# A change to a kernel

A Trainium2 kernel in Tile. Each change is traced through the code before it is run; then its result is given, and at the end why.

## The inputs

From the reference program:

~~~python
D_MODEL = 1024
BATCH = 1
SEQ = 256
DEPTH = 2
D_FF = 2816
DEEPNORM_ALPHA = (2.0 * DEPTH) ** 0.25
DEEPNORM_BETA = (8.0 * DEPTH) ** -0.25
LN_EPS = 1e-5
RMS_EPS = 1e-6
CONV_K = 4
GDN_QK_HEADS = 4
GDN_V_HEADS = 8
GDN_DK = 128
GDN_DV = 128
GDN_CHUNK = 64
GDN_QK_W = GDN_QK_HEADS * GDN_DK
GDN_V_W = GDN_V_HEADS * GDN_DV
GDN_CONV_DIM = 2 * GDN_QK_W + GDN_V_W
SSD_D_INNER = D_MODEL
SSD_HEADDIM = 64
SSD_HEADS = SSD_D_INNER // SSD_HEADDIM
SSD_GROUPS = 2
SSD_STATE = 128
SSD_CHUNK = 128
SSD_CONV_DIM = SSD_D_INNER + 2 * SSD_GROUPS * SSD_STATE
HYB_IN = GDN_CONV_DIM + GDN_V_W + 2 * GDN_V_HEADS + SSD_D_INNER + SSD_CONV_DIM + SSD_HEADS
HYB_OUT = GDN_V_W + SSD_D_INNER
NSA_HEADS = 16
NSA_GROUPS = 2
NSA_DK = 64
NSA_DV = 64
ROPE_DIM = NSA_DK // 4
ROPE_THETA = 500000.0
CMP_LEN = 32
CMP_STRIDE = 16
CMP_HIDDEN = 256
SEL_LEN = 64
SEL_TOPK = 8
SEL_LOCAL = 2
FORCE_SCORE = 1e4
WINDOW = 512
Q_BLOCK = 128
kernel_name = 'hybrid_gdn_ssd_nsa_macaron_deepnorm'
~~~

The reference program's inputs, by name, type and shape:

~~~text
x: float32 [1, 256, 1024]
positions: int32 [1, 256]
ln_g: float32 [2, 3, 1024]
ln_b: float32 [2, 3, 1024]
ffn_w_in: float32 [2, 2, 1024, 5632]
ffn_w_out: float32 [2, 2, 2816, 1024]
hyb_w_in: float32 [1, 1024, 5664]
gdn_conv_w: float32 [1, 4, 2048]
gdn_a_log: float32 [1, 8]
gdn_dt_bias: float32 [1, 8]
gdn_norm_w: float32 [1, 128]
ssd_conv_w: float32 [1, 4, 1536]
ssd_conv_b: float32 [1, 1536]
ssd_a_log: float32 [1, 16]
ssd_dt_bias: float32 [1, 16]
ssd_d: float32 [1, 16]
ssd_norm_w: float32 [1, 1024]
hyb_w_out: float32 [1, 2048, 1024]
nsa_w_in: float32 [1, 1024, 1840]
nsa_cmp_pos: float32 [1, 2, 32, 64]
nsa_cmp_w1: float32 [1, 2, 2048, 256]
nsa_cmp_w2: float32 [1, 2, 256, 64]
nsa_w_out: float32 [1, 1024, 1024]
~~~

## The kernel

This version passes the check below. Parts that the changes do not touch are left out, as marked.

~~~python
import math
from contextlib import ExitStack
import numpy as np
import concourse.bass as bass
import concourse.tile as tile
from concourse import mybir
F32 = mybir.dt.float32
F32R = mybir.dt.float32r
I32 = mybir.dt.int32
AF = mybir.ActivationFunctionType
OP = mybir.AluOpType
AX = mybir.AxisListType.X
AX2 = mybir.AxisListType.XY
PSUM = bass.MemoryType.PSUM
P = 128
# ... lines 16 to 22 left out
CAPS = {
    "m4": (M4, "SB"), "x": (2, "SB"),
    "cv": (3, "SB"),
    "ps": (2, bass.MemoryType.PSUM), "mp": (2, bass.MemoryType.PSUM), "acc": (4, bass.MemoryType.PSUM),
}
QUOTAS = {"M": None, "D": None, "F": None, "S": (8, 8), "Z": (4, 4), "L": (4, 4), "G": (6, 6), "P": (5, 5), "Q": (5, 5), "W": (12, 20), "R": (8, 12)}
KEPT = ("L", "G", "F", "R")
SHARE = {"tensor": 1.0}
NSA_SB = (("acc",), ("acc",), ("ps",), ("ps",))
CATCH = 1
ZERO_AT = 8
ORDER = {
}
ENDS = 3
PAD = 500.0
# ... lines 38 to 44 stand in the diff
DEBUG = None
TRACE = None
class Tl:
    def __init__(self, tag, shape, dtype, name, stream, quota, space):
        self.tag, self.shape, self.dtype, self.name = tag, list(shape), dtype, name
        self.stream, self.quota, self.space = stream, quota, space
        self.real = None
        self.acc = []
        self.left = 0
        self.end = 0.0
        self.order = None
        self.user = None
        self.slot_free = None
    def view(self):
# ... lines 59 to 61 left out
        return V(self, (), 0, self.shape[0], np.arange(n, dtype=np.int32).reshape(self.shape[1:]), self.dtype)
class V:
    def __init__(self, t, chain, p0, p1, ids, dtype):
        self.t, self.chain, self.p0, self.p1, self.ids, self.dtype = t, chain, p0, p1, ids, dtype
# ... lines 66 to 68 left out
    def _new(self, step, ids, p0=None, p1=None, dtype=None):
        return V(self.t, self.chain + (step,), self.p0 if p0 is None else p0, self.p1 if p1 is None else p1, ids,
                 dtype or self.dtype)
# ... lines 72 to 76 left out
    def rearrange(self, pat, **sizes):
        def toks(s):
            out, cur = [], None
            for w in s.replace("(", " ( ").replace(")", " ) ").split():
                if w == "(":
                    cur = []
                elif w == ")":
                    out.append(cur)
                    cur = None
                elif cur is None:
                    out.append([w])
                else:
                    cur.append(w)
            return out
        left, right = (toks(s) for s in pat.split("->"))
        assert left[0] == right[0] and len(left[0]) == 1
        dims = {}
        for grp, n in zip(left[1:], self.ids.shape, strict=True):
            known = 1
            free = None
            for w in grp:
                if w in sizes:
                    dims[w] = sizes[w]
                    known *= sizes[w]
                else:
                    assert free is None
                    free = w
            if free is not None:
                dims[free] = n // known
        names = [w for g in left[1:] for w in g]
        x = self.ids.reshape([dims[w] for w in names])
        x = x.transpose([names.index(w) for g in right[1:] for w in g])
        shape = []
        for g in right[1:]:
            n = 1
            for w in g:
                n *= dims[w]
            shape.append(n)
        return self._new(("re", pat, sizes), x.reshape(shape))
    def to_broadcast(self, shape):
        return self._new(("bc", list(shape)), np.broadcast_to(self.ids, shape[1:]))
    def bitcast(self, dt):
        return self._new(("bit", dt), self.ids, dtype=dt)
    def real(self):
        x = self.t.real
        for s in self.chain:
# ... lines 123 to 126 left out
            elif s[0] == "bc":
                x = x.to_broadcast(s[1])
# ... lines 129 to 134 left out
class Plan:
# ... lines 136 to 142 left out
    def __init__(self):
        self.ops = []
        self.tiles = []
        self.base = 0
# ... lines 147 to 150 left out
    def tile(self, tag, shape, dtype, name, stream="", quota=None, space="SB"):
        t = Tl(tag, shape, dtype, name, stream, quota, space)
        self.tiles.append(t)
        return t.view()
    def add(self, eng, fn, args, kw, alts=None):
        op = Op()
        op.eng, op.fn, op.args, op.kw, op.idx = eng, fn, args, kw, len(self.ops)
        op.prio = op.idx + self.base
# ... lines 159 to 207 left out
    def price(self, op, eng, fn, args, kw):
        def n(a):
            return a.ids.size
        ps = lambda a: isinstance(a, V) and a.t.space == bass.MemoryType.PSUM
        if eng == "tensor":
# ... lines 213 to 215 left out
            N, M = r.ids.size, l.ids.size
            if l.dtype == F32R:
                return N / 2.4 + (14.5 if M > 32 else 7)
            if M <= 32:
                return max(130.0, N * 0.42)
            if M <= 64:
                return 62.0 if N <= 32 else max(122.0, N * 0.88)
            return 4 * max(N, M) / 2.4 + 9
        if fn == "dma_start":
            return 60.0 if eng == "sync" else 900.0
        N = n(args[0]) if isinstance(args[0], V) else n(args[1])
        if isinstance(args[1] if len(args) > 1 else None, V):
            N = max(N, n(args[1]))
        ptr = sum(isinstance(kw.get(k), V) for k in ("scale", "bias"))
# ... lines 230 to 256 left out
        return max(250.0, {"tensor_tensor": N * 2.1 + 150, "memset": N * .83 + 36,
                           "affine_select": N * 1.15 + 170}.get(fn, N * 1.7 + 480))
    def latency(self, op, eng, to):
        late = eng == "tensor" and not op.quad and op.args[1].dtype != F32R and op.args[2].ids.size <= P
        return self.LAT[eng][to] + (self.LATE if late and to != "tensor" else 0.0)
    @staticmethod
    def quadrant(op):
        l, r = op.args[1:3]
        return l.p1 - l.p0 <= 64 or (op.fn != "transpose" and l.dtype != F32R and l.ids.size <= 64)
    @staticmethod
    def port(eng, fn, args):
        if eng == "gpsimd":
            return fn in ("tensor_tensor", "tensor_copy", "affine_select") and args[-1] is not OP.pow
# ... lines 270 to 278 left out
    TABLES = {"Exp": "exp", "Silu": "silu", "Sin": "silu"}
    def order(self, caps):
        ops = self.ops
        for op in ops:
# ... lines 283 to 292 left out
            op.dense = op.eng == "tensor" and op.args[1].dtype == F32R and op.args[2].ids.size >= 256
            op.table = self.TABLES.get(getattr(op.args[2], "name", str(op.args[2])) if op.fn == "activation" else "")
        queues = {}
        for t in sorted((t for t in self.tiles if t.order is not None), key=lambda t: t.order):
            queues.setdefault((t.tag, t.stream), []).append(t)
# ... lines 298 to 313 left out
        def pending_before(tag, stream, idx):
            for k, q in queues.items():
                if k[0] == tag and k[1] != stream and k[1] not in KEPT and (stream, k[1]) != ("R", "W") and heads[k] < len(q) and q[heads[k]].order < idx:
# ... lines 317 to 321 left out
        def try_alloc(key):
            q = queues[key]
            while heads[key] < len(q):
# ... lines 325 to 331 left out
                if t.quota is not None:
                    small, big = t.quota
                    lim = small if pending_before(t.tag, t.stream, t.order) else big
# ... lines 335 to 354 left out
        def deps_done(op):
# ... lines 356 to 359 left out
            if op.alloc:
                for t in op.alloc:
                    blocked[(t.tag, t.stream)].setdefault(id(t), []).append(op)
# ... lines 363 to 497 left out
class K:
# ... lines 499 to 507 left out
    def one(self, shape, name, dtype=F32, bufs=1):
        tag = "c_" + name
        self.caps.setdefault(tag, (bufs, "SB"))
        return self.plan.tile(tag, shape, dtype, name, stream="")
    def sm(self, shape, name, bufs=1, dtype=F32):
        n = 1
        for s in shape[1:]:
            n *= s
        if self.arena is None or self.arena[1] + n > 1024:
            self.arena = [self.m4(1024, "arena"), 0]
        t, o = self.arena
        self.arena[1] += n
        v = t[:shape[0], o:o + n]
        if dtype != F32:
            v = v.bitcast(dtype)
        if len(shape) > 2:
            names = "abcdef"[:len(shape) - 1]
            v = v.rearrange(f"p ({' '.join(names)}) -> p {' '.join(names)}", **dict(zip(names, shape[1:])))
        return v
    def m4(self, n, name, stream="M", dtype=F32):
        quota = QUOTAS[stream]
        return self.plan.tile("m4", [P, 1024], dtype, name, stream=stream, quota=quota)[:, :n]
# ... lines 530 to 532 left out
    def bank(self, tag):
        return self.plan.tile(tag, [P, 512], F32, tag, stream=self.strand if tag in STRANDS else "", space=bass.MemoryType.PSUM)
    def consts(self):
        nc = self.nc
        self.ones = self.one([P, P], "ones")
        nc.gpsimd.memset(self.ones, 1.0)
        def sel(name, op, cm, cj):
            m = self.one([P, P], name)
            nc.gpsimd.affine_select(m, self.ones, pattern=[[cj, P]], compare_op=op, fill=0.0, base=0,
                                    channel_multiplier=cm)
# ... lines 543 to 545 left out
        self.ident = sel("ident", OP.is_equal, 1, -1)
        self.m_le = sel("m_le", OP.is_ge, -1, 1)
        self.m_lt = sel("m_lt", OP.is_gt, -1, 1)
        self.m_gt = sel("m_gt", OP.is_gt, 1, -1)
        self.m_gtr = self.one([P, P], "m_gtr", F32R)
# ... lines 551 to 553 left out
    def copy(self, out, in_):
        self.plan.add("scalar", "activation", (out, in_, AF.Copy), {}, alts=[("vector", "tensor_copy", (out, in_), {})])
# ... lines 556 to 570 left out
        for dst, src in srcs:
# ... lines 572 to 623 left out
        V = self.nc.vector
# ... lines 625 to 637 left out
    def wide(self, w_in, c0, forms, gout, then, far):
        nc, V = self.nc, self.nc.vector
# ... lines 640 to 653 left out
        def add(out, a, b, op=OP.add):
# ... lines 655 to 716 left out
        gh, gl = gout
# ... lines 718 to 736 left out
    def transpose_half(self, x, b, h, q, scale=None, c0=None):
        nc = self.nc
        c0 = q * 512 if c0 is None else c0
        pt = self.bank("mp")
        for j in range(4):
            nc.tensor.transpose(pt[:, j * P:(j + 1) * P], h[:, c0 + j * P:c0 + (j + 1) * P], self.ident)
        src = pt.rearrange("p (k t) -> p k t", k=4)
        if len(x) > 3:
            nc.scalar.activation(x[3][q][:, b], src, AF.Copy)
        if scale is not None:
            hi, lo = (x[e][:, q * 4:q * 4 + 4, b, :] for e in range(2))
            self.plan.add("scalar", "activation", (hi, src, AF.Copy), dict(scale=scale),
                          alts=[("vector", "tensor_scalar", (hi, src, scale, None, OP.mult), {})])
            self.nc.vector.scalar_tensor_tensor(lo, src, scale, hi.bitcast(F32), OP.mult, OP.subtract)
# ... lines 751 to 757 left out
        ps = self.bank("ps")
# ... lines 759 to 764 left out
    def add_two(self, out, ps):
        self.nc.scalar.activation(out, ps[:, T:], AF.Copy)
# ... lines 767 to 826 left out
    def layer_norm(self, b, acc, s, gb, x, last):
        nc, V = self.nc, self.nc.vector
# ... lines 829 to 832 left out
        for c in range(2):
            cs = slice(c * 512, (c + 1) * 512)
# ... lines 835 to 837 left out
        for n, ps in enumerate(acc[b][2:]):
            cs = slice(*cuts[1 + n])
# ... lines 840 to 846 left out
        def rest():
            for c, (c0, c1) in enumerate(cuts):
                cs = slice(c0, c1)
                V.scalar_tensor_tensor(t[:, cs], t[:, cs], mv[:, 0:1], g[:, cs], OP.subtract, OP.mult)
# ... lines 851 to 862 left out
    def scale_h(self, b):
        for c in range(2):
            s = slice(c * 512, (c + 1) * 512)
            self.nc.scalar.activation(self.ah[b][:, s], self.ah[b][:, s], AF.Copy, scale=ALPHA)
    def out_terms(self, acc, terms, first, last, then):
        n = len(terms)
        def go(b, f, c):
            st, w = terms[f]
            cs = slice(c * 512, (c + 1) * 512)
# ... lines 872 to 885 left out
    def first_steps(self, x, w_in, gtiles, gts):
# ... lines 887 to 905 left out
        for b in range(2):
# ... lines 907 to 909 left out
            pt = self.bank("mp")
            for f in range(4):
                nc.tensor.transpose(pt[:, f * P:(f + 1) * P], sg[:, f * P:(f + 1) * P], self.ident)
# ... lines 913 to 916 left out
    def ffn(self, l, j, x, then, last=False):
# ... lines 918 to 920 left out
        acc = self.accs()
# ... lines 922 to 924 left out
        def gtiles(f):
            if f // 2 not in pairs:
                pairs[f // 2] = self.m4(1024, "g", "G", F32R).rearrange("p (a t) -> p a t", a=4)
# ... lines 928 to 930 left out
        def out_mm(b, f, g, wo, cols=range(2)):
            for c in cols:
                cs = slice(c * 512, (c + 1) * 512)
                bs = slice(b * P, (b + 1) * P)
# ... lines 935 to 941 left out
        else:
# ... lines 943 to 945 left out
            for b in range(2):
                for s in range(NT):
# ... lines 948 to 952 left out
                    pt = self.bank("mp")
                    for e in range(2):
                        nc.tensor.transpose(pt[:, e * P:(e + 1) * P], sg[:, e * P:(e + 1) * P], self.ident)
# ... lines 956 to 991 left out
        def seven(n):
            f0 = 2 * steps + 4 * n
            gout = [self.m4(1024, name, "G", F32R).rearrange("p (f t) -> p f t", f=4) for name in ("gh", "gl")]
# ... lines 995 to 1000 left out
        for name in TURNS:
            if name == "S":
# ... lines 1003 to 1007 left out
            elif name == "M":
# ... lines 1009 to 1023 left out
        for n in range(2 if last else 0):
            acc[1].append(self.bank("mp")[:, :256])
            cs = slice(512 + n * 256, 768 + n * 256)
# ... lines 1027 to 1038 left out
    def level_masks(self):
        nc = self.nc
        lm = self.sm([P, 2, 32], "lm")
        for lev in (4, 5):
            n = 1 << lev
            nb = 32 // n
            for c in range(2):
                v = lm[c * 64:(c + 1) * 64, lev - 4, :].rearrange("p (j i) -> p j i", i=n)
                o = self.ones[c * 64:(c + 1) * 64, :32].rearrange("p (j i) -> p j i", i=n)
                nc.gpsimd.affine_select(v, o, pattern=[[-2 * n, nb], [0, n]], compare_op=OP.is_ge, fill=0.0,
                                        base=-n, channel_multiplier=1)
                nc.gpsimd.affine_select(v, v, pattern=[[2 * n, nb], [0, n]], compare_op=OP.is_ge, fill=0.0,
                                        base=2 * n - 1, channel_multiplier=-1)
        hm = self.sm([P, 2], "hm")
        nc.vector.tensor_reduce(hm, self.ident.rearrange("p (q a c) -> p a q c", a=2, c=16), AX2, OP.add)
        return lm, hm
    def conv_tile(self, ps, cw, off, n, c, bias, dst, two):
# ... lines 1056 to 1060 left out
        else:
            nc.scalar.activation(src, ps[:, :T], AF.Copy)
        if bias is None:
            nc.scalar.activation(cv, src, AF.Copy, scale=w(3))
        else:
            nc.scalar.activation(cv, src, AF.Identity, scale=w(3), bias=bias)
        for d in (1, 2, 3):
            nc.vector.scalar_tensor_tensor(cv[:, d:], src[:, :T - d], w(3 - d), cv[:, d:], OP.mult, OP.add)
        nc.scalar.activation(dst, cv, AF.Silu)
    def sigmoid(self, dst, src):
        V = self.nc.vector
        V.tensor_scalar(dst, src, -1.0, 87.0, OP.mult, OP.min)
# ... lines 1073 to 1090 stand in the diff
            for c in range(2):
                ps = self.bank("ps")
                self.proj_tok(x, b, ws[c], ps)
                self.nc.scalar.activation(zs[b][:, c * 512:(c + 1) * 512], ps, AF.Silu)
    def z_gate_steps(self, x, w_in, c0, zs, gated):
        for c in range(2):
            w = self.tok_weights(w_in, c0 + c * 512, 512)
            for b in range(2):
                ps = self.bank("ps")
                for k in range(KD):
                    self.mm3(ps, self.xb(x, b, k), w[k], k == 0, k == KD - 1)
                    yield
                z = zs[b][:, c * 512:(c + 1) * 512]
                self.nc.scalar.activation(z, ps, AF.Copy)
                self.nc.scalar.activation(z, z, AF.Silu)
            gated.append(c)
    def hybrid(self, x, then):
        self.arena = None
        nc, i = self.nc, self.i
        V = nc.vector
# ... lines 1111 to 1120 left out
        pt = self.bank("mp")
        nc.tensor.transpose(pt[:, :125], cwr[:125, :], self.ident[:125, :125])
# ... lines 1123 to 1138 left out
        ps = self.bank("ps")[:32, :T]
# ... lines 1140 to 1142 left out
        self.copy(smT, ps)
        pt = self.bank("mp")
        for b in range(2):
            nc.tensor.transpose(pt[:, b * 32:(b + 1) * 32], smT[:, b * P:(b + 1) * P], self.ident[:32, :32])
        sm = self.sm([P, 2, 32], "smg")
        self.copy(sm, H3(pt[:, :64], 2))
        beta = self.sm([P, 2, 8], "beta")
        self.sigmoid(beta, sm[:, :, 0:8])
        with _Gate(self.plan, len(self.plan.ops) - 3):
            nc.scalar.activation(rate, rate, AF.Exp)
        xs = self.sm([P, 2, 24], "xs")
        V.tensor_tensor(xs, sm[:, :, 8:32], dtb[:, None, :].to_broadcast([P, 2, 24]), OP.add)
        sp = self.sm([P, 2, 24], "sp")
        t1 = self.sm([P, 2, 24], "spt1")
        t2 = self.sm([P, 2, 24], "spt2")
        V.scalar_tensor_tensor(t1, xs, -1.0, xs, OP.mult, OP.max)
        nc.scalar.activation(t1, t1, AF.Exp, scale=-1.0)
        V.tensor_scalar(t2, t1, 2.0, None, OP.add)
        V.reciprocal(t2, t2)
        V.tensor_tensor(t1, t1, t2, OP.mult)
        V.tensor_tensor(t2, t1, t1, OP.mult)
        V.tensor_scalar(sp, t2, 2.0 / 19, 2.0 / 17, OP.mult, OP.add)
        for n in (15, 13, 11, 9, 7, 5, 3, 1):
            V.tensor_tensor(sp, sp, t2, OP.mult)
            V.tensor_scalar(sp, sp, 2.0 / n, None, OP.add)
        V.tensor_tensor(sp, sp, t1, OP.mult)
# ... lines 1169 to 1178 stand in the diff
            nc.tensor.matmul(pg[:, n * 48:(n + 1) * 48], m, gf, start=True, stop=True)
        E = self.sm([P, 3, 2, 24], "E")
        nc.scalar.activation(E.rearrange("p a b h -> p (a b h)"), pg[:, :144], AF.Exp)
        eg, ek = E[:, 0], E[:, 1]
        kT = H3(self.m4(1024, "kT"), 4)
        qT = H3(self.m4(1024, "qT"), 4)
        def gdn_conv(dests, banks=("ps", "ps")):
            for n in range(0, len(dests), 2):
                w = self.unit_cols(w_in, dests[n][0] * P, 256)
                for e in range(2):
                    c, dst = dests[n + e]
                    ps = self.bank(banks[e])
                    yield from self.proj_steps(x, w[e], ps[:, :T])
                    self.conv_tile(ps, cw, 0, 16, c, None, dst, False)
        for _ in gdn_conv([(4 + n, kT[:, n, :]) for n in range(4)] + [(n, qT[:, n, :]) for n in range(4)], ("ps", "acc")):
            pass
        pn = self.bank("mp")[:64, :T]
# ... lines 1196 to 1203 left out
        self.copy(snT, pn)
        pn = self.bank("mp")
        for b in range(2):
            nc.tensor.transpose(pn[:, b * 64:(b + 1) * 64], snT[:, b * P:(b + 1) * P], self.ident[:64, :64])
# ... lines 1208 to 1214 left out
        nc.gpsimd.tensor_tensor(fl(rn), fl(ss), self.mhalf.to_broadcast([P, 16]), OP.pow)
        rkinv = self.sm([P, 2, 4], "rkinv")
        V.tensor_tensor(rkinv, ss[:, :, 0, :], rn[:, :, 0, :], OP.mult)
        rk2 = self.sm([P, 2, 4], "rk2")
        V.tensor_tensor(rk2, rn[:, :, 0, :], rn[:, :, 0, :], OP.mult)
        rq = self.sm([P, 2, 4], "rq")
        V.tensor_scalar(rq, rn[:, :, 1, :], 128.0 ** -0.5, None, OP.mult)
        bp = self.sm([P, 2, 8], "bp")
        for b in range(2):
            V.tensor_tensor(two(bp[:, b, :]), two(beta[:, b, :]), rk2[:, b, :, None].to_broadcast([P, 4, 2]), OP.mult)
        bcT = xT = snw = None
        oT, blk, vts = [None, None], [], [None, None]
        over, turned, gated = [], [], []
        def delta():
# ... lines 1229 to 1235 stand in the diff
                    nc.tensor.matmul(pq[:, h * P:(h + 1) * P], kT[:, h, tb], qT[:, h, tb], start=True, stop=True)
                kq = self.m4(1024, "kq")
                km, qm = H3(kq[:, :512], 4), H3(kq[:, 512:], 4)
                V.tensor_tensor(km, H3(pk, 4), self.m_lt[:, None, :].to_broadcast([P, 4, P]), OP.mult)
                V.tensor_tensor(qm, H3(pq, 4), self.m_le[:, None, :].to_broadcast([P, 4, P]), OP.mult)
                AT = H3(self.m4(1024, f"AT{b}"), 8)
                yield
                for h in range(8):
                    V.scalar_tensor_tensor(AT[:, h, :], DT[:, h, :], bp[:, b, h:h + 1], km[:, h // 2, :], OP.mult, OP.mult)
                d4 = DT.rearrange("p (h r) t -> p h r t", r=2)
                V.tensor_tensor(d4, d4, qm[:, :, None, :].to_broadcast([P, 4, 2, P]), OP.mult)
                blk.append(dict(attnT=DT, AT=AT))
            QS = [slice(32 * Q, 32 * Q + 32) for Q in range(4)]
# ... lines 1249 to 1254 left out
            nc.gpsimd.affine_select(W, W, pattern=[[1, 16], [-1, 16]], compare_op=OP.not_equal, fill=1.0, base=0,
                                    channel_multiplier=0)
            for b in range(2):
                yield
                for Q in range(4):
                    self.copy(z5(Z)[QS[Q], :, :, b, :].rearrange("p r a h -> p h a r"),
# ... lines 1261 to 1264 left out
            for j in range(15):
                u = tmp[:, j + 1:, :j + 1]
                V.tensor_tensor(u, Ab[:, j + 1:, j, None].to_broadcast([P, 15 - j, j + 1]),
                                W[:, j, None, :j + 1].to_broadcast([P, 15 - j, j + 1]), OP.mult)
                V.tensor_tensor(W[:, j + 1:, :j + 1], W[:, j + 1:, :j + 1], u, OP.subtract)
# ... lines 1270 to 1280 left out
            CP = [slice(0, 64), slice(64, 128)]
            for b, Y in enumerate(Ys):
                for Q in range(4):
                    self.copy(Y[QS[Q], :, QS[Q]].rearrange("p h (a r) -> p h a r", a=2),
                              z5(Zt)[QS[Q], :, :, b, :].rearrange("p r a h -> p h a r"))
                for q in range(2):
                    yield
                    pt = self.bank("acc")
                    for h in range(4):
                        nc.tensor.transpose(pt[:, h * P:(h + 1) * P], Y[:, q * 4 + h, :], self.ident)
                    for cp in CP:
                        self.copy(X[cp, b * 8 + q * 4:b * 8 + q * 4 + 4, :], H3(pt, 4)[cp, :, cp])
# ... lines 1293 to 1295 left out
            for lev in (4, 5):
# ... lines 1297 to 1305 left out
                V.tensor_tensor(half(Tt, 0), packed(pT), m[:, None].to_broadcast([P, 16, nb, n]), OP.mult)
# ... lines 1307 to 1313 left out
                for b, Y in enumerate(Ys):
                    for cp in CP:
                        y = half(Y[cp, :, cp], 1)
                        V.tensor_tensor(y, y, packed(pY[cp, b * 256:(b + 1) * 256]), OP.subtract)
                V.tensor_tensor(half(X, 0), half(X, 0), packed(pX), OP.subtract)
# ... lines 1319 to 1322 left out
            for b in range(2):
# ... lines 1324 to 1326 left out
                self.copy(Tt[64:128, b * 8:b * 8 + 8], H3(pT[b], 8)[64:128])
            yield
            pY = [self.bank("acc") for b in range(2)]
            for b, Y in enumerate(Ys):
# ... lines 1331 to 1333 left out
                V.tensor_tensor(Y[0:64, :, 64:128], Y[0:64, :, 64:128], H3(pY[b], 8)[0:64], OP.subtract)
            kx = self.m4(1024, "kx")
            for n, r in enumerate((kT, qT)):
# ... lines 1337 to 1339 left out
                self.copy(kx[:, n * 512:(n + 1) * 512], pt)
# ... lines 1341 to 1346 left out
            for b, d in enumerate(blk):
                tb = slice(b * P, (b + 1) * P)
# ... lines 1349 to 1365 left out
                for q in range(2):
# ... lines 1367 to 1370 left out
                    if b == 0:
                        V.tensor_tensor(vx[:, q * 4:q * 4 + 4, :], H3(ps, 4),
                                        bk[:, q * 4:q * 4 + 4, None].to_broadcast([P, 4, P]), OP.mult)
                    V.tensor_tensor(vn[:, q * 4:q * 4 + 4, :], H3(ps, 4),
                                    bp[:, b, q * 4:q * 4 + 4, None].to_broadcast([P, 4, P]), OP.mult)
                d['vn'] = vn
            oT[0] = self.new_x()
            for b, d in enumerate(blk):
                tb = slice(b * P, (b + 1) * P)
                attnT, vn = d['attnT'], d['vn']
                o = H3(self.m4(1024, f"o{b}"), 8)
                for q in range(2):
                    qs = slice(q * 4, q * 4 + 4)
                    if b == 1:
# ... lines 1385 to 1389 left out
                        V.tensor_tensor(o[:, qs, :], H3(ps, 4), eg[:, 1, qs, None].to_broadcast([P, 4, P]), OP.mult)
# ... lines 1391 to 1396 left out
                    else:
                        self.copy(o[:, qs, :], H3(ps, 4))
# ... lines 1399 to 1402 left out
                V.tensor_reduce(so[:, 0, :], sq, AX, OP.add)
                rqb = self.sm([P, 8], "rqb", bufs=2)
                V.tensor_copy(two(rqb), rq[:, b, :, None].to_broadcast([P, 4, 2]))
# ... lines 1406 to 1408 left out
                nc.gpsimd.tensor_tensor(so[:, 3, :], so[:, 2, :], self.mhalf.to_broadcast([P, 8]), OP.pow)
# ... lines 1410 to 1417 left out
        def space():
# ... lines 1419 to 1421 left out
            for b, d in enumerate(blk):
                tb = slice(b * P, (b + 1) * P)
                vt = H3(self.m4(1024, f"vt{b}"), 8)
                for q in range(2):
                    yield
                    pt = self.bank("mp")
                    for h in range(4):
                        nc.tensor.transpose(pt[:, h * P:(h + 1) * P], vT[q][:, h, tb], self.ident)
                    V.tensor_tensor(vt[:, q * 4:q * 4 + 4, :].rearrange("p (h r) t -> p h r t", r=2),
                                    pt.rearrange("p (h r t) -> p h r t", h=2, r=2),
                                    rkinv[:, b, q * 2:q * 2 + 2, None, None].to_broadcast([P, 2, 2, P]), OP.mult)
                vts[b] = vt
            snw = self.m4(1024, "snw", "S")
            with self.late():
                nc.sync.dma_start(snw, i['ssd_norm_w'].partition_broadcast(P).rearrange("p a d -> p (a d)"))
            bcT = H3(self.m4(1024, "bcT", "S"), 4)
            xT = [H3(self.m4(1024, f"xT{n}", "S"), 4) for n in range(2)]
            dests = [(8 + n, bcT[:, n, :]) for n in (0, 2, 1, 3)] + [(n, xT[n // 4][:, n % 4, :]) for n in range(8)]
            for n in range(0, 12, 2):
                ws = [self.unit_cols(w_in, 4112 + dests[n][0] * P, 256)] if n > 2 else []
                for e in range(2):
                    c, dst = dests[n + e]
# ... lines 1444 to 1446 left out
                    self.conv_tile(ps, cw, 64, 12, c, cw[:, 112 + c:113 + c], dst, True)
# ... lines 1448 to 1451 left out
        def space2():
# ... lines 1453 to 1455 left out
            for q in range(2):
                while len(over) <= q:
                    yield 'wait'
                cols = slice(q * 512, (q + 1) * 512)
                hs = slice(8 + q * 8, 16 + q * 8)
                xds, ys = (self.m4(1024, f"{n}{q}", "S").rearrange("p (b c) -> p b c", b=2) for n in ("xdt", "y"))
                for b in range(2):
                    tb = slice(b * P, (b + 1) * P)
                    xdt, y = xds[:, b], ys[:, b]
                    yield
                    pt = self.bank("mp")
                    for c in range(4):
                        nc.tensor.transpose(pt[:, c * P:(c + 1) * P], xT[q][:, c, tb], self.ident)
                    V.tensor_tensor(hv(xdt), hv(pt), sp[:, b, hs, None].to_broadcast([P, 8, 64]), OP.mult)
                    V.tensor_tensor(hv(y), hv(pt), dsk[:, q * 8:q * 8 + 8, None].to_broadcast([P, 8, 64]), OP.mult)
                    pc = self.bank("mp")[:, :(2 - b) * P]
                    nc.tensor.matmul(pc, bcT[:, q, tb], bcT[:, 2 + q, b * P:T], start=True, stop=True)
                    cb = self.sm([P, P], "cb", bufs=2)
                    V.tensor_tensor(cb, pc[:, :P], self.m_le, OP.mult)
                    if b == 0:
                        cx = self.sm([P, P], "cx")
# ... lines 1477 to 1483 stand in the diff
                    for h in range(8):
                        nc.tensor.matmul(ps[:, h * 64:(h + 1) * 64], G[:, h, :], xdt[:, h * 64:h * 64 + 64], start=True, stop=True)
                    V.tensor_tensor(y, y, ps, OP.add)
                    if b == 1:
                        yield
                        po = self.bank("mp")
                        nc.tensor.matmul(po, cx, xds[:, 0], start=True, stop=True)
                        t = self.m4(512, "yo", "S")
                        V.tensor_tensor(hv(t), hv(po), eg[:, 1, hs, None].to_broadcast([P, 8, 64]), OP.mult)
                        V.tensor_tensor(y, y, t, OP.add)
                    else:
                        V.tensor_tensor(hv(xdt), hv(xdt), ek[:, 0, hs, None].to_broadcast([P, 8, 64]), OP.mult)
                    while len(gated) <= q:
# ... lines 1497 to 1499 left out
                    sq = self.m4(512, "ysq", "S")
# ... lines 1501 to 1509 left out
        acc = []
        def out_a():
# ... lines 1512 to 1514 left out
            for s in range(4):
                wo = self.unit_rows(w_out, 2 * s, 2, 0, D)
                for e in range(2):
                    for b in range(2):
                        for c in range(2):
                            cs = slice(c * 512, (c + 1) * 512)
# ... lines 1521 to 1523 left out
        self.weave(list(zip((delta(), space(), gate(), space2(), out_a()), W_HYB)))
# ... lines 1525 to 1529 left out
    def rope_tables(self):
        nc, V = self.nc, self.nc.vector
        pi = self.sm([P, 2], "posi", dtype=I32)
# ... lines 1533 to 1541 left out
        V.tensor_tensor(ang, pf[:, :, None].to_broadcast([P, 2, 8]), frq[:, None, :].to_broadcast([P, 2, 8]), OP.mult)
# ... lines 1543 to 1549 left out
        M = 1.5 * 2.0 ** 23
        self.cs = []
        for n, (q, off) in enumerate(((0.25, math.pi / 2), (0.0, 0.0))):
# ... lines 1553 to 1555 left out
            V.tensor_scalar(k, k, M, None, OP.add)
            V.tensor_scalar(k, k, M, None, OP.subtract)
# ... lines 1558 to 1569 left out
    def rope(self, x, b, heads):
        c, s = (t[:, b, None, :].to_broadcast([P, heads, 8]) for t in self.cs)
# ... lines 1572 to 1578 left out
        self.tt(x1, a, d, OP.subtract)
        self.tt(x2, e, f, OP.add)
    def nsa(self, x, then):
        self.arena = None
        nc, i = self.nc, self.i
        V = nc.vector
# ... lines 1585 to 1591 left out
        pt = self.bank("mp")
        nc.tensor.transpose(pt[:, :32], pr, self.ident[:32, :32])
# ... lines 1594 to 1599 left out
        def chunk(r):
            out = []
            for k0, nk in ((0, 3), (3, 3), (6, 2)):
                v3 = lambda t, nk=nk: t[:, :nk * 280].rearrange("p (k n) -> p k n", k=nk)
                ks = slice(k0, k0 + nk)
# ... lines 1605 to 1612 left out
        def kv(b):
            for r in range(2):
                ps = self.bank("ps")
                yield from self.proj_tok_steps(x, b, ws[r], ps[:, :280])
                nc.scalar.activation(ktok[:, b, r, :, 0, :], H3(ps[:, :128], 2), AF.Copy)
                self.copy(vtok[:, b, r, :], ps[:, 128:256])
                self.copy(gat[:, b, r * 24:(r + 1) * 24], ps[:, 256:280])
        mz = H3(self.m4(512, "mz"), 4)
        nc.gpsimd.memset(mz, 0.0)
        nc.gpsimd.affine_select(mz, mz, pattern=[[0, 4], [-1, P]], compare_op=OP.is_ge, fill=-BIG, base=0,
                                channel_multiplier=1)
        fixed = self.m4(1024, "fixed", dtype=F32R)
        mr, idr = H3(fixed[:, :512], 4), fixed[:, 512:640]
        self.copy(mr, mz)
        self.copy(idr, self.ident)
        cm = self.sm([P, 2, 2, 15], "cm")
        for b in range(2):
            nc.gpsimd.affine_select(cm[:, 0, b, :], self.ones[:, :15], pattern=[[-16, 15]], compare_op=OP.is_ge,
                                    fill=0.0, base=b * P - 31, channel_multiplier=1)
        V.tensor_scalar(cm[:, 1], cm[:, 0], BIG, -BIG, OP.mult, OP.add)
        def blk(name, w):
            m = self.sm([P, P // w], name)
            nc.gpsimd.affine_select(m, self.ones[:, :P // w], pattern=[[-w, P // w]], compare_op=OP.is_ge, fill=0.0,
                                    base=0, channel_multiplier=1)
            nc.gpsimd.affine_select(m, m, pattern=[[w, P // w]], compare_op=OP.is_ge, fill=0.0,
                                    base=w - 1, channel_multiplier=-1)
# ... lines 1639 to 1641 left out
        V.tensor_reduce(i4, self.ident.rearrange("p (n j) -> p j n", j=32), AX, OP.add)
        q = [self.m4(1024, f"q{b}") for b in range(2)]
        qT = [H3(self.m4(1024, f"qT{b}"), 8) for b in range(2)]
        qs = [[H3(self.m4(1024, f"qs{b}{g}", dtype=F32R), 8) for g in range(2)] for b in range(2)]
        def queries(g, w, bs):
            gs = slice(g * 512, (g + 1) * 512)
            for b in bs:
# ... lines 1649 to 1652 left out
                nc.scalar.activation(q[b][:, gs], ps, AF.Copy, scale=0.125)
                yield
                pt = self.bank("mp")
                for c in range(4):
                    nc.tensor.transpose(pt[:, c * P:(c + 1) * P], q[b][:, g * 512 + c * P:g * 512 + (c + 1) * P], self.ident)
                self.copy(qT[b][:, g * 4:g * 4 + 4, :], H3(pt, 4))
                self.rope(H3(q[b][:, gs], 8), b, 8)
                yield
                pt = self.bank("mp")
                for c in range(4):
                    nc.tensor.transpose(pt[:, c * P:(c + 1) * P], q[b][:, g * 512 + c * P:g * 512 + (c + 1) * P], self.ident)
                s = qs[b][g].rearrange("p (c two) t -> p c two t", two=2)
                up, dn = slice(0, 64), slice(64, 128)
                for e, (hi, lo) in enumerate(((up, dn), (dn, up))):
                    src = H3(pt, 4)[hi]
                    self.copy(s[hi, :, e, :], src)
                    V.tensor_tensor(s[lo, :, e, :], src, s[hi, :, e, :].bitcast(F32), OP.subtract)
                done.add(("q", g, b))
        kd = [self.m4(1024, f"kd{n}", dtype=F32R).rearrange("p (g r t) -> p g r t", g=2, r=2) for n in range(2)]
        def keys(b):
            self.rope(ktok[:, b, :, :, 0, :].rearrange("p r g d -> p (r g) d"), b, 4)
            nc.gpsimd.tensor_copy(ktok[:, b, :, :, 1, :], ktok[:, b, :, :, 0, :])
            pt = self.bank("mp")
            for r in range(2):
                for g in range(2):
                    o = (g * 2 + r) * P
                    nc.tensor.transpose(pt[:, o:o + P], ktok[:, b, r, g].rearrange("p c d -> p (c d)"), self.ident)
            tb = slice(b * P, (b + 1) * P)
# ... lines 1681 to 1704 left out
        X = self.m4(1024, "X").rearrange("p (v k g c) -> p v k g c", v=2, k=16, g=2)
        def compress_in():
            nc.gpsimd.memset(X[:, :, :, :, 15:16], 0.0)
            for v in range(2):
                ps = self.bank("ps")[:, :T]
                yield from self.proj_steps(x, wc[v], ps)
                for g in range(2):
                    src = ps[g * 64:(g + 1) * 64]
                    self.copy(F[0:64, v, g, :], src)
                    self.copy(F[64:128, v, g, 0:255], src[:, 1:256])
                for a in range(2):
                    f = F[:, v, :, 16 * a:16 * a + 240].rearrange("p g (c k two) -> p k g c two", k=8, two=2)[:, :, :, :, 0]
                    V.tensor_tensor(X[:, v, a * 8:(a + 1) * 8, :, :15], f,
                                    pos[:, v, a * 8:(a + 1) * 8, None, None].to_broadcast([P, 8, 2, 15]), OP.add)
            done.add("X")
        def compress():
            yield from wait("X")
            for v in range(2):
                ph = self.bank("mp")[:, :256]
# ... lines 1724 to 1732 left out
                self.copy(part, ph)
                yield
                pm = self.bank("mp")
# ... lines 1736 to 1739 left out
                if v == 0:
                    yield
                    pk = self.bank("mp")
# ... lines 1743 to 1745 left out
                    V.tensor_tensor(kcb, H3(pk[:, :32], 2)[:, :, None, :].to_broadcast([P, 2, 2, 16]),
                                    b64[:, None, :, None].to_broadcast([P, 2, 2, 16]), OP.mult)
                else:
                    hr = self.m4(512, "hr").rearrange("p (a g n c) -> p a g n c", a=2, g=2, n=8)
                    V.tensor_copy(hr.rearrange("p a g n c -> p (a g) n c"),
                                  hid.rearrange("p a g c -> p (a g) c")[:, :, None, :].to_broadcast([P, 4, 8, 16]))
                    yield
                    pv = self.bank("mp")
# ... lines 1754 to 1757 left out
                    V.tensor_tensor(vbd, H3(pv[:, :128], 2)[:, :, None, :].to_broadcast([P, 2, 8, 64]),
                                    b16[:, None, :, None].to_broadcast([P, 2, 8, 64]), OP.mult)
        def cmp_probs(g, b):
            gv = gat[:, b, g * 24:(g + 1) * 24].rearrange("p (h r) -> p h r", r=3)
            pc = self.bank("mp")
            for c in range(4):
                nc.tensor.matmul(pc[:, c * 32:(c + 1) * 32], qT[b][:, g * 4 + c, :], kcb[:, g].rearrange("p h c -> p (h c)"),
# ... lines 1765 to 1768 left out
            V.tensor_tensor(ev, H3(pc[:, :128], 8)[:, :, :15], cm[:, 1, b, None, :].to_broadcast([P, 8, 15]), OP.add)
            mx = self.sm([P, 3, 8], "mxc", bufs=2)
            V.tensor_reduce(mx[:, 0], ev, AX, OP.max)
            V.tensor_tensor(ev, ev, mx[:, 0, :, None].to_broadcast([P, 8, 15]), OP.subtract)
            nc.scalar.activation(ev, ev, AF.Exp)
            V.tensor_tensor(ev, ev, cm[:, 0, b, None, :].to_broadcast([P, 8, 15]), OP.mult)
            V.tensor_reduce(mx[:, 1], ev, AX, OP.add)
# ... lines 1776 to 1778 left out
            V.tensor_tensor(ev, ev, mx[:, 2, :, None].to_broadcast([P, 8, 15]), OP.mult)
            yield
            pt = self.bank("mp")
            nc.tensor.transpose(pt[:, :P], e.rearrange("p h c -> p (h c)"), self.ident)
            self.copy(eT[b][:, g], pt[:, :P])
# ... lines 1784 to 1786 left out
        HALF = [slice(0, 64), slice(64, 128)]
        SB, turn = NSA_SB, [0]
        def attend(g, b):
            N = (b + 1) * P
# ... lines 1791 to 1793 left out
            for half in range(2):
                sc = self.sm([P, 2, 2, 4], "asum", bufs=4)
                tiles = []
                for h0 in range(0, 4, per):
# ... lines 1798 to 1813 left out
                    V.tensor_reduce(nm.rearrange("p h r -> p (h r)"), H3(ps, per * 2), AX, OP.max, negate=True)
                    if h0 % (2 if b else 4) == 0:
                        tiles.append(self.m4(1024, "P", "P").rearrange("p (h r t) -> p h r t", r=2, t=N))
                    pt_ = tiles[-1]
                    hb = h0 % (2 if b else 4)
                    for n in range(per):
                        for r in range(2):
                            nc.scalar.activation(pt_[:, hb + n, r, :], s4[:, n, r, :], AF.Exp, bias=nm[:, n, r:r + 1],
# ... lines 1822 to 1834 left out
                for r in range(2):
                    tq = None
                    for kb in range(b + 1):
# ... lines 1838 to 1841 left out
                        if b == 0:
                            if r == 0:
                                tl = self.m4(1024, "PT", "Q")
                            dst = tl[:, r * 512:(r + 1) * 512]
                        else:
                            if kb == 0:
                                tl = self.m4(1024, "PT", "Q")
                            dst = tl[:, kb * 512:(kb + 1) * 512]
# ... lines 1850 to 1881 left out
        acc = []
# ... lines 1883 to 1967 left out
        if a.dtype.kind in "iu":
# ... lines 1969 to 1976 left out
~~~

## The check

Each version is built for the chip and then run in the instruction-level simulator with its race detector on. The run must end, and the outputs must be finite and agree with the reference within bounds. A version can fail by a data race, a semaphore race, a deadlock, NaN or inf, wrong values, a read of memory that it has not written, or a refusal by the build. The simulator fills memory that was never written with NaN and refuses most reads of bytes that still belong to an earlier tile. Tile gives a tile its slot at its first write; tiles of one tag take their slots in the order in which the code first writes them, while other ready work may be reordered; a deadlock over slots is found when the kernel is built.

## Change 1, to the kernel above

~~~diff
--- before.py
+++ after.py
@@ -38,7 +38,7 @@
 FAR = (0, 1, 1, 2)
 TURNS = "SFSacdobeoofgaotocdoobefMogtaoocdbeofgaotocdbeoofgotoo"
 STRANDS = ("mp",)
-W_HYB, W_NSA = (50.9, 102.3, 19.2, 17.4, 39.1), (42.1, 42.5, 86.9, 13.8)
+W_HYB, W_NSA = (55.2, 126.5, 20.7, 8.8, 33.4), (42.1, 42.5, 86.9, 13.8)
 KEEP_WARM = 5500
 def H3(t, h):
     return t.rearrange("p (h t) -> p h t", h=h)
@@ -1073,18 +1073,17 @@
         self.nc.scalar.activation(dst, dst, AF.Exp)
         V.tensor_scalar(dst, dst, 1.0, None, OP.add)
         V.reciprocal(dst, dst)
-    def decays(self, g, dst, stream, bank):
+    def decays(self, form, b, n0, dst, stream, bank):
         nc = self.nc
+        cums, gsel, mov = form
+        sta = H3(self.m4(256, "sta", stream, F32R), 2)
         for q in range(2):
-            bm = self.m4(1024, "bm", stream, F32R).rearrange("p (e h t) -> p e h t", e=2, h=4)
-            for e in range(2):
-                nc.gpsimd.affine_select(bm[:, e], g[e][:, q * 4:q * 4 + 4, None].to_broadcast([P, 4, P]),
-                                        pattern=[[0, 4], [1, P]], compare_op=OP.is_ge, fill=0.0, base=0,
-                                        channel_multiplier=-1)
             ps = self.bank(bank)
-            for e in range(2):
-                nc.tensor.matmul(ps, self.m_gtr, bm[:, e].rearrange("p h t -> p (h t)"), start=e == 0, stop=e == 1)
-            nc.scalar.activation(dst[:, q * 4:q * 4 + 4, :], H3(ps, 4), AF.Exp)
+            nc.scalar.activation(sta[:, q], cums[:, 1, b], AF.Copy, scale=gsel[:, n0 + q:n0 + q + 1])
+            nc.tensor.matmul(ps, sta[:, q], mov[:, b].rearrange("p h t -> p (h t)"), start=True, stop=True)
+            d = dst[:, q * 4:q * 4 + 4, :]
+            nc.scalar.activation(d, H3(ps, 4), AF.Relu, scale=-1.0)
+            nc.scalar.activation(d, d, AF.Exp, scale=-1.0)
     def z_gate(self, x, w_in, c0, zs):
         ws = [self.tok_weights(w_in, c0 + c * 512, 512) for c in range(2)]
         for b in range(2):
@@ -1169,10 +1168,30 @@
         V.scalar_tensor_tensor(sp, xs, 0.0, sp, OP.max, OP.add)
         g = self.sm([P, 2, 24], "g24")
         V.scalar_tensor_tensor(g, sp, -1.0, rate[:, None, :].to_broadcast([P, 2, 24]), OP.mult, OP.mult)
-        gh, gl = (self.sm([P, 2, 24], n, dtype=F32R) for n in ("gh", "gl"))
-        V.tensor_copy(gh, g)
-        V.tensor_tensor(gl, g, gh.bitcast(F32), OP.subtract)
-        g2 = [gh, gl]
+        rep = self.m4(256, "rep").rearrange("p (b q j) -> p b q j", b=2, q=4)
+        nc.gpsimd.memset(rep, 0.0)
+        for n in range(2):
+            nc.scalar.activation(rep[:, :, 2 * n:2 * n + 2, :24], g[:, :, None, :].to_broadcast([P, 2, 2, 24]), AF.Copy,
+                                 scale=1.0 - 2.0 * n)
+        hsel, gsel = self.sm([P, 4], "hsel"), self.sm([P, 8], "gsel")
+        V.tensor_reduce(hsel, self.ident.rearrange("p (m h) -> p h m", h=4), AX, OP.add)
+        V.tensor_reduce(gsel, self.ident.rearrange("p (q g h) -> p g q h", q=4, g=8), AX2, OP.add)
+        pc = self.bank("mp")[:, :256]
+        for b in range(2):
+            nc.tensor.matmul(pc[:, b * P:(b + 1) * P], rep[:, b].rearrange("p q j -> p (q j)"), self.m_le, start=True, stop=True)
+        cums = self.m4(512, "cums", dtype=F32R).rearrange("p (e b t) -> p e b t", e=2, b=2)
+        for e in range(2):
+            r, o = slice(e * 64, e * 64 + 64), slice(64 - e * 64, 128 - e * 64)
+            r2 = slice(e * 64 + 32, e * 64 + 64)
+            self.copy(cums[o, e], self.ones[o, None, :].to_broadcast([64, 2, P]))
+            nc.scalar.activation(cums[r, e], H3(pc, 2)[r], AF.Copy)
+            V.tensor_tensor(cums[r2, e], H3(pc, 2)[r2], cums[r2, e].bitcast(F32), OP.subtract)
+        cums = cums.bitcast(F32)
+        mov = self.m4(1024, "mov", dtype=F32R).rearrange("p (b h t) -> p b h t", b=2, h=4)
+        for b in range(2):
+            V.tensor_tensor(mov[:, b], cums[:, 0, b, None, :].to_broadcast([P, 4, P]),
+                            hsel[:, :, None].to_broadcast([P, 4, P]), OP.mult)
+        form = cums, gsel, mov
         pg = self.bank("mp")
         gf = g.rearrange("p b h -> p (b h)")
         for n, m in enumerate((self.m_le, self.m_gt, self.ones)):
@@ -1229,7 +1248,7 @@
             for b in range(2):
                 tb = slice(b * P, (b + 1) * P)
                 DT = H3(self.m4(1024, f"DT{b}"), 8)
-                self.decays([t[:, b, 0:8] for t in g2], DT, "M", "acc")
+                self.decays(form, b, 0, DT, "M", "acc")
                 pk, pq = self.bank("acc"), self.bank("acc")
                 for h in range(4):
                     nc.tensor.matmul(pk[:, h * P:(h + 1) * P], kT[:, h, tb], kT[:, h, tb], start=True, stop=True)
@@ -1477,7 +1496,7 @@
                         self.copy(cx, pc[:, P:])
                     G = H3(self.m4(1024, "G", "S"), 8)
                     yield
-                    self.decays([t[:, b, 8 + q * 8:16 + q * 8] for t in g2], G, "S", "mp")
+                    self.decays(form, b, 2 + 2 * q, G, "S", "mp")
                     V.tensor_tensor(G, G, cb[:, None, :].to_broadcast([P, 8, P]), OP.mult)
                     yield
                     ps = self.bank("mp")
~~~

### Trace

1. The hunks in order.
 - `W_HYB` changes five weave weights, so only the emission order moves.
 - `decays` drops the two "bm" tiles, their gpsimd selects and `self.m_gtr`. It gains one 256-column F32R "sta" tile per call and a Copy with `scale` into it per q, has one F32R matmul per q instead of two, and gains a Relu into `dst` ahead of the Exp.
 - The setup drops `gh`, `gl` and `g2`. It adds m4 tiles "rep", "cums" and "mov", arena pieces `hsel` (4) and `gsel` (8), and one "mp" bank `pc`.
 - The delta call passes `b, 0`, and the space2 call passes `b, 2 + 2 * q`.

2. "rep" comes first. `memset(rep, 0.0)` fills 256 columns as b=2, q=4, j=32. For n=0 the activation writes q=0,1, j<24 with +g; for n=1 it writes q=2,3 with scale -1. Both sides are [P,2,2,24]. Columns j=24..31 keep zero, so the matmul's stationary operand is written everywhere.

3. Next is `pc`. For b=0 the output is columns 0..127, for b=1 columns 128..255, each with contraction over 128 time rows against `m_le`. The mask comes from `sel("m_le", OP.is_ge, -1, 1)`, which is 1 where column ≥ partition, so `pc[(q j), t]` is the inclusive cumulative sum.

 Does the second `start=True` damage the first result in the same bank? The Trainium skill's PSUM page says such a matmul clears the written bits and not the data. Each half is a single complete matmul, so nothing later accumulates onto b=0. Rows 0..63 hold +cum twice, rows 64..127 -cum twice.

4. Then "cums", as [P, e, b, t].
 - e=0: r=0:64, o=64:128, r2=32:64. Rows 64..127 become 1; rows 0..63 become the F32R rounding of +cum; rows 32..63 are then overwritten by `pc` minus that rounding.
 - e=1: r=64:128, o=0:64, r2=96:128. Rows 0..63 become 1, rows 64..95 the rounded -cum, and rows 96..127 its remainder.

 Every row of both planes has a writer. Row 32+j of `pc` equals row j, as q=0 and q=1 carry the same g, so the remainder matches its head.

5. Are the operands of that subtraction legal? One input is PSUM, the other SBUF, both on the same 32 partitions, and the output covers the same SBUF bytes with the same pattern. That is one PSUM input and one SBUF input, so neither the two-PSUM limit nor the clause for two SBUF inputs in different quadrants applies. Activations start at partition 0 or 64 for 64 rows. Copy, subtract and the later bitcast view name the same tile, so Tile orders them.

6. The selectors. `"p (m h) -> p h m"` with h=4, summed over m, gives `hsel[p,h]` = 1 when p mod 4 = h. `"p (q g h) -> p g q h"` with q=4 and g=8 leaves h=4; the XY sum gives `gsel[p,g]` = 1 when (p div 4) mod 8 = g. Since j = p mod 32 = 4·g + h, the pair picks head 4g+h. The 24 heads use groups 0..5.

7. Now the product. `mov[p,h,t]` is plane 0 times `hsel`: cum pieces on rows below 64, ones above. `sta[:, q]` is plane 1 times one `gsel` column: ones below 64, -cum pieces above. For output (s, h, t), the four surviving rows are j, 32+j, 64+j and 96+j. They add hi(cum_t) + lo(cum_t) - hi(cum_s) - lo(cum_s), which is cum_t - cum_s. Shapes are [128,128] against [128,512], giving one full 2 KiB bank.

 The factors 0 and 1 are exact, and both operands are written through F32R views before the matmul.

8. Do the group numbers match the old head slices? Delta uses n0=0, with groups 0 and 1, which are heads 0..7, as `t[:, b, 0:8]` did. In space2, q=0 uses groups 2,3 for heads 8..15 and q=1 uses groups 4,5 for heads 16..23. The highest index is `gsel[:, 5:6]`, inside eight columns. The inner loop's q is local to `decays`.

9. Is the sign right after two activations? g is -sp·rate, with rate an Exp and sp a softplus, so cum falls with time. For t ≥ s, ps ≤ 0 up to rounding; `Relu` with scale -1 gives -ps, and `Exp` with scale -1 gives exp(ps). For t < s, ps > 0, Relu gives 0 and the result is 1, so no overflow can occur.

 The unwanted ones must be masked. In delta, AT multiplies by `km`, masked with `m_lt`, and `d4` multiplies by `qm`, masked with `m_le`. In space2, G multiplies by `cb`, formed as `pc[:, :P]` times `self.m_le`. All consumers of the triangle are covered.

10. Could cancellation spoil the values? Each cumulative sum is carried as a rounded value plus its remainder. The Trainium skill does not say how many bits F32R keeps, but a two-piece split gives the remainder its own rounding, and the result then passes through exp of a non-positive number. A difference error relative to |cum| remains small where the decay is not already negligible. The check's bound is not printed.

11. Slots. Old stream "S" at the decays call held snw, bcT, two xT, xdt, y, G and bm, eight against `(8, 8)`; now sta takes the eighth place, and one tile is asked for instead of two in turn. sta is released after the q=1 matmul. The "yo" and "ysq" tiles follow G and sta as before.

 "cums" and "mov" are two stream "M" tiles held from setup until space2's last decays; before, g2 lay in arena tiles. Stream M has no quota, and two bm tiles per call are gone from it. Can two long-held slots starve delta? `M4` and the allocator's body are left out, so that sum cannot be formed; this stays open.

12. Banks. `pc` is read by the two Copies and two subtractions, all before `pg` is needed for writing, and "mp" has two banks. Each decays bank now has one reader, the Relu; the Exp works in SBUF on the same `d`. The Exp and Relu are ordered by the shared bytes. `AF.Relu` is in every shipped table set according to the Trainium skill's ScalarE page, so no missing-table result arises.

13. Leftover names. `g2` is replaced in both calls, and `g` is still read by `pg`. `form` is bound before either generator runs in `weave`. `self.m_gtr` remains written and possibly unused, which harms nothing. The new weights in `W_HYB` still number five for the five zipped generators.

14. Weighing: the algebra, indices, masks and operand rules close in the printed lines. The riskiest new access is the partially overwritten `cums` plane, closed by `nc.scalar.activation(cums[r, e], H3(pc, 2)[r], AF.Copy)` and `V.tensor_tensor(cums[r2, e], H3(pc, 2)[r2], ...)` together with the copy to `cums[o, e]`, which give every row its value. The residual risk is a slot deadlock from holding "cums" and "mov", with precision behind it. The forecast is that the version passes.

Verdict before the run: it passes the check (chance of passing: 82 in 100).

### Result

The version passed the check.

## Why change 1 passed

A near version produced NaN or inf:

~~~text
NonfiniteError: dt.float32@acc_487_2536_set:[[512, 128], [1, 512]]_acted has 319 nonfinite elements, 0.48675537109375%
~~~

From that version to this one:

~~~diff
--- before.py
+++ after.py
@@ -39,5 +39,5 @@
 TURNS = "SFSacdobeoofgaotocdoobefMogtaoocdbeofgaotocdbeoofgotoo"
 STRANDS = ("mp",)
-W_HYB, W_NSA = (49.0, 126.5, 20.7, 10.9, 33.8), (42.1, 42.5, 86.9, 13.8)
+W_HYB, W_NSA = (55.2, 126.5, 20.7, 8.8, 33.4), (42.1, 42.5, 86.9, 13.8)
 KEEP_WARM = 5500
 def H3(t, h):
@@ -1082,5 +1082,7 @@
             nc.scalar.activation(sta[:, q], cums[:, 1, b], AF.Copy, scale=gsel[:, n0 + q:n0 + q + 1])
             nc.tensor.matmul(ps, sta[:, q], mov[:, b].rearrange("p h t -> p (h t)"), start=True, stop=True)
-            nc.scalar.activation(dst[:, q * 4:q * 4 + 4, :], H3(ps, 4), AF.Exp)
+            d = dst[:, q * 4:q * 4 + 4, :]
+            nc.scalar.activation(d, H3(ps, 4), AF.Relu, scale=-1.0)
+            nc.scalar.activation(d, d, AF.Exp, scale=-1.0)
     def z_gate(self, x, w_in, c0, zs):
         ws = [self.tok_weights(w_in, c0 + c * 512, 512) for c in range(2)]
@@ -1248,5 +1250,4 @@
                 DT = H3(self.m4(1024, f"DT{b}"), 8)
                 self.decays(form, b, 0, DT, "M", "acc")
-                V.tensor_scalar(DT, DT, 1.0, None, OP.min)
                 pk, pq = self.bank("acc"), self.bank("acc")
                 for h in range(4):
@@ -1497,5 +1498,5 @@
                     yield
                     self.decays(form, b, 2 + 2 * q, G, "S", "mp")
-                    V.scalar_tensor_tensor(G, G, 1.0, cb[:, None, :].to_broadcast([P, 8, P]), OP.min, OP.mult)
+                    V.tensor_tensor(G, G, cb[:, None, :].to_broadcast([P, 8, P]), OP.mult)
                     yield
                     ps = self.bank("mp")
~~~

The easiest place to break was the exponential of the unmasked triangle. The one-matmul form gives cum_t - cum_s for every pair. g is minus softplus times an Exp, so for t < s the difference is positive and can grow past the fp32 range of Exp. The replaced code masked `bm` with `affine_select` before its matmul, so its Exp saw only sums that were not positive.

`nc.scalar.activation(d, H3(ps, 4), AF.Relu, scale=-1.0)` turns a positive difference into 0; the Exp with `scale=-1.0` then gives 1 there and exp(ps) elsewhere. `m_lt`, `m_le` and `cb` zero the unwanted ones.

The near version applied Exp straight to `H3(ps, 4)` and clamped afterwards, with `OP.min` against 1.0 in delta and in space2. Its message counts 319 nonfinite elements; 319 of 128 × 512 is the 0.4868 percent printed, one full "acc" bank. The likely site is delta's call, which passes "acc"; the message does not name the call. The rule comes from the message: the check refuses a nonfinite activation result on the way, even where a later min would remove it. Whether the late clamp gives right values on a chip is not run.

The trace in hindsight. Step 9 decided it: "For t < s, ps > 0, Relu gives 0 and the result is 1, so no overflow can occur" is the property the near version lacked. Step 14 ranked the `cums` plane as riskiest, but the near run points to Exp on the pairs with t < s, which lie below the diagonal of the [s, t] result. Step 12's "all before `pg` is needed for writing" holds only as the order in which the code is written; other ready work may be reordered, and two "mp" banks do not establish an order of execution. Step 11 depended on `M4` and the left-out allocator, and step 10 on an unprinted bound and F32R precision. The pass settles both for this build and these inputs: no slot deadlock, and values within the check's bounds. It says nothing about the chip.

To carry over. When a masked sum is replaced by a difference of cumulative sums, check the exponent's sign on the unwanted triangle, and that the clamp stands before Exp, since the check refuses an inf on the way.
